# A change to a kernel

A Trainium2 kernel in raw Bass. Each change is traced through the code before it is run; then its result is given, and at the end why.

## The inputs

From the reference program:

~~~python
D_MODEL = 1024
BATCH = 1
SEQ = 512
DEPTH = 1
DEC_BATCH = 8
DEC_SEQ = 4
PAST_LEN = 1024
PAGE_SIZE = 128
D_CONV = D_MODEL // 2
CONV_GROUPS = 8
CONV_W = 3
N_HEADS = 4
HEAD_DK = 64
HEAD_DV = 2 * HEAD_DK
D_ATTN = N_HEADS * HEAD_DV
D_MIX = D_CONV + D_ATTN
D_IN = 3 * D_CONV + 3 * D_ATTN
N_MEM = 256
MEM_HEADS = 4
MEM_DH = D_MODEL // MEM_HEADS
D_FF = 2816
FFN_W = 3
REL_BUCKETS = 32
REL_MAX_EXACT = 16
REL_MAX_DIST = 128
Q_BLOCK = 128
EPS = 1e-6
NEG = -1e30
kernel_name = "hymba_conv_diffattn_decoder_step"
~~~

The reference program's inputs, by name, type and shape:

~~~text
x_prompt: float32 [1, 512, 1024]
x_sample: float32 [8, 4, 1024]
mem_prompt: float32 [1, 256, 1024]
cache_k: float32 [1, 80, 128, 4, 128]
cache_v: float32 [1, 80, 128, 4, 128]
page_table: int32 [8, 8]
state_conv_mix: float32 [1, 8, 2, 512]
state_conv_ffn: float32 [1, 8, 2, 5632]
cache_mem_k: float32 [1, 8, 256, 4, 256]
cache_mem_v: float32 [1, 8, 256, 4, 256]
rel_bias: float32 [32, 4]
norm_mix_w: float32 [1, 1024]
w_in: float32 [1, 1024, 3072]
conv_mix_w: float32 [1, 3, 512]
conv_mix_b: float32 [1, 512]
lambda_q1: float32 [1, 64]
lambda_k1: float32 [1, 64]
lambda_q2: float32 [1, 64]
lambda_k2: float32 [1, 64]
subln_w: float32 [1, 128]
w_out: float32 [1, 1024, 1024]
norm_cross_w: float32 [1, 1024]
norm_mem_w: float32 [1, 1024]
w_cq: float32 [1, 1024, 1024]
w_ckv: float32 [1, 1024, 2048]
w_co: float32 [1, 1024, 1024]
norm_ffn_w: float32 [1, 1024]
w_up: float32 [1, 1024, 5632]
conv_ffn_w: float32 [1, 3, 5632]
conv_ffn_b: float32 [1, 5632]
w_down: float32 [1, 2816, 1024]
norm_final_w: float32 [1024]
~~~

## The kernel

This version passes the check below. Parts that the changes do not touch are left out, as marked.

~~~python
from contextlib import ExitStack
import numpy as np
import concourse.bass as bass
from concourse import mybir
F32 = mybir.dt.float32
F32R = mybir.dt.float32r
I32 = mybir.dt.int32
ALU = mybir.AluOpType
ACT = mybir.ActivationFunctionType
AX = mybir.AxisListType
P = 128
D_MODEL, SEQ, DEC_BATCH, DEC_SEQ, PAST, PAGE = 1024, 512, 8, 4, 1024, 128
D_CONV, HEADS, DK, DV, N_MEM, D_FF, BUCKETS = 512, 4, 64, 128, 256, 2816, 32
# ... lines 14 to 16 left out
KT = D_MODEL // P
CT = D_CONV // P
FT = D_FF // P
HALF_P, HALF_S = SEQ // 2, DEC_BATCH * DEC_SEQ // 2
HALF = HALF_P + HALF_S
TOK = 2 * HALF
BLOCK = [0, P, HALF + HALF_S, HALF + HALF_S + P]
NPAGES = PAST // PAGE
GROUPS, GB = 2, 4
# ... lines 26 to 28 left out
PAGE_RING, C_PAGE_RING = 16, 8
# ... lines 30 to 67 left out
        tiles.append(dict(phase=phase, kind=kind, i=i, weight=weight, row0=row0, kt=rows // P,
                          col=col, first=all(w["phase"] != phase for w in tiles), n=len(tiles)))
# ... lines 70 to 76 left out
        for j, kind in enumerate(("gb", "gc", "u")):
# ... lines 78 to 86 left out
    for phase, kind, i in FFN_ORDER:
# ... lines 88 to 93 left out
TILES = make_tiles()
TILE = {(t["phase"], t["kind"], t["i"]): t["n"] for t in TILES}
def make_schedule():
# ... lines 97 to 108 left out
    tile("in", "q", 3)
    s += [("near",), ("q_blocks",)]
    fill = [("in", "k", h) for h in range(HEADS)] + [("in", "v", h) for h in range(HEADS)]
# ... lines 112 to 137 stand in the diff
    for u in range(len(units) + 4):
        tick = []
        if 0 <= u - 1 < len(units):
# ... lines 141 to 159 left out
    late = []
    for part in plan:
        f = fill.pop(0)
        tile(*f)
        if f[1] == "u":
            part = part + [("conv", f[2]), ("mix", f[2])]
# ... lines 166 to 173 stand in the diff
    for n, step in enumerate(ticks):
        if n == 3:
            s.append(("s_out", 1))
# ... lines 177 to 192 left out
        if step[0] == "p_score":
            s.extend(late[:1])
            late = late[1:]
# ... lines 196 to 216 left out
        if n == 0:
            s.append(("mem_out", KT - 1))
    s.append(("cq_blocks",))
# ... lines 220 to 228 stand in the diff
        if 1 <= j < 9:
            s.append(("c_mix", *units[j - 1]))
        if j < 8:
            s.append(("c_score", *units[j]))
        if 1 <= j < 9:
# ... lines 234 to 247 stand in the diff
            s += [("apply", "up", n - 1), ("squares", n - 1, "x")]
        if n in (4, 6):
            s.append(("state_in", (n - 4) // 2))
    s += [("apply", "up", KT - 1), ("squares", KT - 1, "x")]
    for phase, kind, n in FFN_ORDER:
# ... lines 253 to 273 left out
            break
    return s
SCHEDULE = make_schedule()
# ... lines 277 to 287 stand in the diff
           (0, 1): "F2", (1, 1): "F3", (2, 1): "T0", (3, 1): "T1", (4, 1): "S1"}
Y_ENGINE = {(i, j): "act" if (i + j) % 2 == 0 else "dve" for i in range(5) for j in range(2)}
def number_fills():
    count = dict(S0=0, S1=0, T0=0, T1=0, F0=0, F1=0, F2=0, F3=0)
    out, held = [], {}
    def use(slot):
        count[slot] += 1
        return slot, count[slot] - 1
    for step in SCHEDULE:
        kind = step[0]
        uses = [use(slot) for slot in FILLS.get(kind, [])]
# ... lines 299 to 308 stand in the diff
            uses = uses[:1]
        if kind == "s_pv":
            if step[2] == 0:
                held["s", step[1]] = use("S1")
            uses = [held["s", step[1]]]
        if kind in ("s_new", "s_norm"):
# ... lines 315 to 319 left out
        if kind in ("p_norm", "p_scale"):
# ... lines 321 to 338 left out
        if kind == "state_out":
            uses = [use("T0" if step[1] % 2 == 0 else "T1")]
        latest = {slot: n - 1 for slot, n in count.items()}
# ... lines 342 to 349 stand in the diff
def cross_page(g, cache, kt, b):
    return ((g * 2 + (cache == "v")) * 2 + kt) * GB + b
def build(nc, t):
    ctx = ExitStack()
    with ctx:
        sems = {}
        def sem(name):
            if name not in sems:
                sems[name] = ctx.enter_context(nc.semaphore(name))
            return sems[name]
        def sb(name, shape, dtype=F32, stack=ctx, side=None):
            return stack.enter_context(nc.sbuf_tensor(name, shape, dtype, side=side))
# ... lines 362 to 379 left out
        def lend(area, start, shape):
            n = int(np.prod(shape))
            v = area[:, start:start + n]
            if len(shape) == 1:
                return v
            names = " ".join(f"d{i}" for i in range(len(shape)))
            return v.rearrange(f"p ({names}) -> p {names}", **{f"d{i}": m for i, m in enumerate(shape)})
# ... lines 387 to 389 left out
        right = ExitStack()
        early_pages = [sb(f"early_pages{i}", [P, KT, TOK], F32, right, "right") for i in range(2)]
        right.close()
        right = ExitStack()
        b_hi = sb("b_hi", [P, KT, TOK], F32R, right, "right")
        b_lo = sb("b_lo", [P, KT, TOK], F32R, right, "right")
        right.close()
        right = ExitStack()
        c_hi = sb("c_hi", [P, KT, TOK], F32R, right, "right")
        c_lo = sb("c_lo", [P, KT, TOK], F32R, right, "right")
# ... lines 400 to 406 stand in the diff
        one = ExitStack()
        q_t = sb("q_t", [P, HEADS, TOK], F32, one)
        k_t = sb("k_t", [P, HEADS, TOK], F32, one)
        v_tok = sb("v_tok", [P, 5, HEADS * DV], F32, one)
# ... lines 411 to 418 left out
        turned = sb("turned", [P, 2 * GB * 4 * P], F32, one)
# ... lines 420 to 423 left out
        page_ids = sb("page_ids", [1, DEC_BATCH * NPAGES], I32, one)
        one.close()
        x_tok = lend(pages, 0, (4, D_MODEL))
        p_exp = lend(pages, 0, (2, 2, SEQ))
# ... lines 428 to 434 stand in the diff
        rel = turned[:, 1536 + DIST:1536 + DIST + HEADS]
        mem_tok = lend(turned, 0, (2, D_MODEL))
        mem_t = lend(turned, 2 * D_MODEL, (KT, N_MEM))
        mix_in = v_tok[:, 0, :]
        lams = lend(v_tok[:, 1, :], 0, (4, DK))
        gates = lend(norm_area, 0, (2, TOK))
# ... lines 441 to 446 left out
        k_out = o_sb
# ... lines 448 to 454 left out
        qc_rows = sb("qc_rows", [P, KT, DEC_BATCH, 32], F32, two)
        c_pages = sb("c_pages", [P, C_PAGE_RING, D_MODEL], F32, two)
# ... lines 457 to 474 left out
        proj = [ctx.enter_context(nc.psum_tensor(f"proj{i}", [P, 2, 512], F32)) for i in range(2)]
        score = ctx.enter_context(nc.psum_tensor("score", [P, 2, 512], F32))
        bank = {"S0": score[:, 0, :], "S1": score[:, 1, :]}
        for name in ("T0", "T1"):
            bank[name] = ctx.enter_context(nc.psum_tensor(name, [P, 512], F32))[:, :]
# ... lines 480 to 484 left out
        tile_done = sem("tile_done")
        tile_out = [sem("tile_out0"), sem("tile_out1")]
        full = {s: sem(f"full_{s}") for s in ("S0", "S1", "T0", "T1", "F0", "F1", "F2", "F3")}
        free = {s: sem(f"free_{s}") for s in ("S0", "S1", "T0", "T1", "F0", "F1", "F2", "F3")}
        ready = {ph: sem(f"ready_{ph}") for ph in ("in", "mem", "cq", "up", "final")}
        def page(n):
            slot = n % PAGE_RING
            if slot >= 2 * GB:
                return pages[:, (slot - 2 * GB) * HEADS * DV:(slot - 2 * GB + 1) * HEADS * DV]
            area = early_pages[slot // GB][:, CT:KT, :].rearrange("p a b -> p (a b)")
            return area[:, slot % GB * HEADS * DV:(slot % GB + 1) * HEADS * DV]
        def wait_full(eng, use):
            eng.wait_ge(full[use[0]], use[1] + 1)
# ... lines 498 to 500 left out
        def wait_taken(eng, slot, n):
            eng.wait_ge(free[slot], n + 1)
        def wait_tile_out(eng, n):
            eng.wait_ge(tile_out[n % 2], n // 2 + 1)
        def free_dims(ap, start, dims):
            return bass.AP(ap.tensor, ap.offset + start, [list(ap.ap[0])] + [list(d) for d in dims])
# ... lines 507 to 539 left out
        use_of = {step: uses for step, uses, _ in NUMBERED}
        latest_at = {step: latest for step, _, latest in NUMBERED}
        attn_parts = {s: n for n, s in enumerate(s for s in SCHEDULE if s[0] in ("s_out", "p_out"))}
        LAST = len(TILES) - 1
        block = ctx.enter_context(nc.Block())
        @block.sync
        def _(sp):
            def load_weights(n):
# ... lines 548 to 550 left out
                if n >= W_RING:
                    sp.wait_ge(tile_done, n - W_RING + 1)
                src = t[w["weight"]][0, w["row0"]:w["row0"] + w["kt"] * P, w["col"]:w["col"] + P]
                sp.dma_start(w_raw[:, n % W_RING, 0:w["kt"], :],
                             src.rearrange("(k p) n -> p k n", p=P)).then_inc(w_loaded[n % W_RING], 16)
            def load_self(g, cache, kq):
                src = t["cache_k" if cache == "k" else "cache_v"]
                order = [(b, pg) for b in range(GB) for pg in range(2)]
                if cache == "v":
                    order = [(b, pg) for pg in range(2) for b in range(GB)]
                physical = []
# ... lines 562 to 568 stand in the diff
                    if before < 0:
                        if n == 2 * GB:
                            sp.wait_ge(free["T1"], use_of["x_in", 4][1][1] + 1)
                            sp.wait_ge(free["T0"], use_of["x_in", 4][0][1] + 1)
                    else:
# ... lines 574 to 585 stand in the diff
                for b in range(GB):
                    n = cross_page(g, cache, kt, b)
                    before = n - C_PAGE_RING
# ... lines 589 to 603 stand in the diff
                sp.dma_start(x_tok[:, i, :], xp[:, i, :]).then_inc(sem(f"x_loaded{i}"), 16)
            load_weights(0)
            sp.dma_start(x_tok_s[0:32, :], t["x_sample"].rearrange("b q c -> (b q) c")).then_inc(sem("x_loaded4"), 16)
            sp.dma_start(page_ids[:, :], t["page_table"].rearrange("(o b) n -> o (b n)", o=1)).then_inc(sem("ids_loaded"), 16)
            for n in range(1, 4):
                load_weights(n)
            sp.wait_ge(sem("ids_loaded"), 16)
# ... lines 611 to 614 left out
            for step, uses, latest in NUMBERED:
                kind, arg = step[0], step[1] if len(step) > 1 else None
                if kind == "tile":
                    load_weights(step[1] + 4)
                    if step[1] == TILE["cq", "cq", 0]:
                        sp.wait_ge(tile_done, MEM_FIRST + 1)
                        sp.wait_ge(sem("k_saved"), 128)
                        sp.wait_ge(sem("v_saved"), 32)
                        sp.wait_ge(sem("mix_saved"), 32)
                        load_cross(*cross_loads.pop(0))
                    if step[1] == TILE["cq", "cq", 3]:
                        load_cross(*cross_loads.pop(0))
                    if step[1] == CO_FIRST + 1:
                        sp.wait_ge(tile_done, CO_FIRST + 1)
                        sp.wait_ge(sem("mv_saved"), 16)
                        sp.wait_ge(sem("mk_saved0"), 16 * 4)
# ... lines 631 to 645 stand in the diff
                    for half in range(2):
                        wait_taken(sp, *use_of["y_out", arg, half][0])
                    if arg < 4:
                        sp.dma_start(t["out_y_prompt"][0, arg * P:(arg + 1) * P, :], y_out[arg]
# ... lines 650 to 789 left out
        def _(pe):
            def tile(n, latest, first_half):
# ... lines 792 to 799 left out
                for k in range(middle) if first_half else range(middle, w["kt"]):
# ... lines 801 to 815 left out
                    for a, (wt, act) in enumerate(((w_h, hi), (w_h, lo), (w_l, hi))):
                        for half in range(halves):
                            mm = pe.matmul(proj[n % 2][:, half, 0:width], wt,
# ... lines 819 to 822 left out
            def last_half(half):
# ... lines 824 to 827 left out
                for k in range(TILES[LAST]["kt"]):
# ... lines 829 to 833 left out
                    mm = pe.matmul(out, w_l, hi[:, k, cols], start=False, stop=(k == TILES[LAST]["kt"] - 1))
                mm.then_inc(tile_done if half else sem("last_half_done"), 1)
            def turn(use, parts):
                wait_empty(pe, use)
                for src, col in parts:
                    rows = src.shape[0]
                    width = int(np.prod(src.shape[1:]))
                    mm = pe.transpose(bank[use[0]][0:width, col:col + rows], src, ident[0:rows, 0:rows])
                mm.then_inc(full[use[0]], 1)
            for step, uses, latest in NUMBERED:
# ... lines 844 to 851 left out
                elif kind == "x_in":
                    pe.wait_ge(sem("ident_loaded"), 16)
                    pe.wait_ge(sem(f"x_loaded{arg}"), 16)
                    src = x_tok[:, arg, :] if arg < 4 else x_tok_s[0:32, :]
                    for j in range(2):
                        turn(uses[j], [(src[:, (4 * j + d) * P:(4 * j + d + 1) * P], d * P) for d in range(4)])
                elif kind == "norm":
                    m = norms.index(arg)
                    pe.wait_ge(sem("ones_set"), 1)
                    if arg == "final":
                        wait_empty(pe, uses[0])
                        pe.wait_ge(sem("sums_added"), KT * m + KT - 1)
                        for i in range(5):
                            first = BLOCK[i] if i < 4 else HALF_P
                            pe.wait_ge(sem("last_squared"), 1 if i < 2 else 2)
                            pe.matmul(bank["S0"][:, i:i + 1], sums[:, first:first + P], ones[:, 0:1], start=True, stop=False)
                            mm = pe.matmul(bank["S0"][:, i:i + 1], square[:, 1, first:first + P], ones[:, 0:1],
                                           start=False, stop=True)
                        mm.then_inc(full["S0"], 1)
# ... lines 871 to 877 left out
                elif kind == "bias":
# ... lines 879 to 881 left out
                    pe.matmul(bank["S0"][0:HEADS, 0:DIST], rel[0:BUCKETS + 1, :], onehot[0:BUCKETS + 1, :],
                              start=True, stop=True).then_inc(full["S0"], 1)
                elif kind in ("tile", "half_tile"):
                    tile(arg, latest, kind == "half_tile")
                elif kind in ("k_out", "v_out"):
                    wait_tile_out(pe, TILE["in", kind[0], arg])
                    if kind == "k_out":
                        turn(uses[0], [(block_cols(k_t, arg, i), i * P) for i in range(4)])
                        turn(uses[1], [(block_cols(k_t, arg, 4), 0)])
# ... lines 891 to 924 stand in the diff
                    if len(uses) > 1:
                        wait_empty(pe, uses[1])
                        for h in range(HEADS):
                            mm = pe.matmul(bank["S1"][:, 0:32],
                                           q_rows[:, h, GB * g:GB * g + GB, :].rearrange("p b r -> p (b r)"),
                                           k_t[:, h, HALF_P:HALF + HALF_S], start=(h == 0), stop=(h == HEADS - 1))
                        mm.then_inc(full["S1"], 1)
                elif kind == "s_turn":
                    pe.wait_ge(sem("s_prob"), arg + 1)
                    turn(uses[0], [(s_sb[:, j * P:(j + 1) * P], j * P) for j in range(4)])
                    turn(uses[1], [(s_sb[:, (4 + j) * P:(5 + j) * P], j * P) for j in range(4)])
                    turn(uses[2], [(s_sb[:, PAST:PAST + 32], 0)])
                elif kind == "s_pv":
                    g, kq = step[1:]
                    if kq == 0:
                        wait_empty(pe, uses[0])
                        wait_taken(pe, *use_of["s_turn", g][1])
                        wait_taken(pe, *use_of["s_turn", g][2])
                        pe.wait_ge(sem("s_keys_zero"), 1)
                    for pg in range(2):
                        for b in range(GB):
                            n = self_page(g, "v", kq, b, pg)
                            pe.wait_ge(sem(f"page_loaded{n % PAGE_RING}"), 16 * (n // PAGE_RING + 1))
                            mm = pe.matmul(bank["S1"][32 * b:32 * b + 32, :], s_keys[:, (2 * kq + pg) * GB + b, :],
                                           page(n), start=(kq == 0 and pg == 0), stop=False,
                                           tile_position=(0, 32 * b))
                        mm.then_inc(sem("v_pages_read"), 1)
                elif kind == "s_new":
                    use = use_of["v_out", HEADS - 1][1]
                    wait_taken(pe, *use)
                    for b in range(GB):
                        mm = pe.matmul(bank["S1"][32 * b:32 * b + 32, :], s_keys[0:32, 8 * GB + b, :],
# ... lines 957 to 961 left out
                elif kind == "p_score":
# ... lines 963 to 966 left out
                    for half in range(i // 2 + 1):
                        first = half * HALF_P
                        width = min((i + 1) * P - first, HALF_P)
                        for c in range(2):
# ... lines 971 to 973 left out
                            mm = pe.matmul(bank[uses[c][0]][:, first:first + width], block_cols(q_t[rows, :, :], h, i),
# ... lines 975 to 983 left out
                elif kind == "p_pv":
# ... lines 985 to 991 left out
                    for j in range(i + 1):
                        mm = pe.matmul(bank["T1"][:, h * P:(h + 1) * P], p_keys[:, u % 2, j, :],
# ... lines 994 to 1008 left out
                elif kind == "mem_out":
                    wait_tile_out(pe, TILE["mem", "mem", arg])
                    src = mk_t[:, arg, :] if arg < KT else mv_t[:, arg % 2, :]
                    turn(uses[0], [(src[:, i * P:(i + 1) * P], i * P) for i in range(2)])
                elif kind == "c_score":
                    hp, i = step[1:]
                    if hp == 0 and i == 0:
                        for d in (KT - 2, KT - 1):
                            wait_tile_out(pe, TILE["cq", "cq", d])
                    wait_empty(pe, uses[0])
                    for h2 in range(2):
                        for d in range(2):
                            mm = pe.matmul(bank["S1"][:, h2 * N_MEM:(h2 + 1) * N_MEM],
                                           block_cols(qc_t, 2 * (2 * hp + h2) + d, i),
                                           mk_t[:, 2 * (2 * hp + h2) + d, :], start=(d == 0), stop=(d == 1))
                    mm.then_inc(full["S1"], 1)
                elif kind == "c_turn":
                    hp, i = step[1:]
# ... lines 1027 to 1030 left out
                elif kind == "c_pv":
                    wait_taken(pe, *use_of["mem_out", 2 * KT - 1][0])
                    wait_taken(pe, *use_of["c_turn", 1, 3][0])
                    wait_empty(pe, uses[0])
                    for kt in range(2):
# ... lines 1036 to 1059 stand in the diff
                    pe.wait_ge(sem("cs_prob"), arg + 1)
                    turn(uses[0], [(c_s[:, kt * P:(kt + 1) * P], kt * P) for kt in range(2)])
                elif kind == "cs_pv":
                    g, kt = step[1:]
                    if kt == 0:
                        wait_empty(pe, uses[0])
                        wait_empty(pe, uses[1])
                        wait_taken(pe, *use_of["cs_turn", g][0])
                    for half in range(2):
                        for b in range(GB):
                            n = cross_page(g, "v", kt, b)
                            if half == 0:
                                pe.wait_ge(sem(f"c_page_loaded{n % C_PAGE_RING}"), 16 * (n // C_PAGE_RING + 1))
                            mm = pe.matmul(bank[uses[half][0]][32 * b:32 * b + 32, :], cs_keys[:, kt, 32 * b:32 * b + 32],
                                           c_pages[:, n % C_PAGE_RING, half * 512:(half + 1) * 512], start=(kt == 0), stop=(kt == 1),
                                           tile_position=(0, 32 * b))
                        if kt == 1:
                            mm.then_inc(full[uses[half][0]], 1)
                    if kt == 0:
                        mm.then_inc(sem("cv_pages_read"), 1)
# ... lines 1080 to 1101 left out
        def _(act):
# ... lines 1103 to 1133 left out
            for step, uses, latest in NUMBERED:
# ... lines 1135 to 1147 left out
                elif kind == "x_in":
                    wait_full(act, uses[0])
                    src = quads[uses[0][0]]
# ... lines 1151 to 1223 left out
                elif kind == "bias":
                    wait_full(act, uses[0])
                    act.activation(dist_vec[0:HEADS, :], bank["S0"][0:HEADS, 0:DIST], ACT.Copy).then_inc(free["S0"], 1)
                elif kind == "tile":
# ... lines 1228 to 1233 left out
                    if w["kind"] == "mem":
# ... lines 1235 to 1239 left out
                        act.activation(dst, out[:, 0, 0:N_MEM], ACT.Copy).then_inc(tile_out[arg % 2], 1)
                elif kind == "k_out":
                    wait_full(act, uses[1])
                    if arg:
                        act.wait_ge(sem("k_saved"), 32 * arg)
                    act.activation(k_out_s, bank["T1"][0:32, 0:P], ACT.Copy).then_inc(free["T1"], 1)
                elif kind == "v_out":
# ... lines 1247 to 1256 stand in the diff
                                   ).then_inc(sem("s_exp"), 1)
                elif kind == "s_norm":
                    wait_full(act, uses[0])
# ... lines 1260 to 1266 left out
                    rstd_of(small[:, 9:10], small[:, 8:9], 1.0 / DV).then_inc(sem("s_rstd"), 1)
                    act.wait_ge(sem("s_row_scale"), arg + 1)
                    for h in range(HEADS):
                        cols = slice(h * P, (h + 1) * P)
                        ins = act.activation(o_sb[:, cols], bank["S1"][:, cols], ACT.Copy, scale=small[:, 10 + h:11 + h])
                        ins.then_inc(sem("act_side") if h < HEADS - 1 else free["S1"], 1)
# ... lines 1273 to 1312 left out
                elif kind == "mix_out":
                    wait_full(act, uses[0])
                    act.activation(mix_out[0:18, :], bank["S0"][0:18, :], ACT.Copy).then_inc(free["S0"], 1)
                elif kind == "mem_out":
                    wait_full(act, uses[0])
                    src = bank["T0"][:, 0:N_MEM].rearrange("p (i c) -> p i c", c=P)
                    if arg < KT:
                        if arg >= 2:
                            act.wait_ge(sem(f"mk_saved{arg % 2}"), 16 * (arg // 2))
                        act.activation(m_stage[:, arg % 2, :, :], src, ACT.Copy).then_inc(free["T0"], 1)
# ... lines 1323 to 1325 left out
                elif kind == "c_score":
                    v = 4 * step[1] + step[2]
                    act.wait_ge(sem("c_max"), v + 1)
                    for h2 in range(2):
                        col = 2 * (v % 2) + h2
                        act.activation(c_exp[:, v % 2, h2, :], bank["S1"][:, h2 * N_MEM:(h2 + 1) * N_MEM], ACT.Exp,
                                       bias=c_small[:, col:col + 1], accum_out=c_small[:, 4 + col:5 + col]
                                       ).then_inc(sem("act_side") if h2 == 0 else free["S1"], 1)
# ... lines 1334 to 1343 stand in the diff
                                   ).then_inc(sem("cs_exp"), 1)
                elif kind == "cs_turn":
                    wait_full(act, uses[0])
                    act.activation(cs_keys, bank["T0"][:, 0:N_MEM].rearrange("p (i c) -> p i c", c=P), ACT.Copy
                                   ).then_inc(free["T0"], 1)
                elif kind == "cs_out":
                    wait_full(act, uses[0])
                    ins = act.activation(o_cross[:, 0:512], bank["S0"], ACT.Copy)
                    ins.then_inc(free["S0"], 1)
# ... lines 1353 to 1359 left out
                elif step == ("state_in", 0):
                    wait_full(act, uses[0])
                    act.activation(f_prefix[:, 0:FT, :], bank["T0"][:, 0:FT * 16].rearrange("p (i c) -> p i c", c=16),
                                   ACT.Copy).then_inc(free["T0"], 1)
# ... lines 1364 to 1401 left out
        def _(dve):
# ... lines 1403 to 1434 left out
            for step, uses, latest in NUMBERED:
# ... lines 1436 to 1450 left out
                elif kind == "x_in":
                    wait_full(dve, uses[1])
                    src = quads[uses[1][0]]
# ... lines 1454 to 1563 left out
                elif kind == "conv":
# ... lines 1565 to 1570 left out
                    wait_taken(dve, *use_of["setup_2",][1])
# ... lines 1572 to 1584 left out
                elif kind == "k_out":
                    wait_full(dve, uses[0])
                    if arg:
                        dve.wait_ge(sem("k_saved"), 32 * arg)
                    dve.tensor_copy(k_out, bank["T0"]).then_inc(free["T0"], 1)
# ... lines 1590 to 1602 stand in the diff
                        dve.wait_ge(sem("near_ready"), 2)
                    far = near_s[:, 0:1]
                    if kq < 3:
                        dve.tensor_scalar(s_sb[:, kq * 256:kq * 256 + 256], bank["S0"][:, 0:256], far, None, ALU.add
                                          ).then_inc(free["S0"], 1)
                    else:
                        side(dve.tensor_scalar(s_sb[:, 768:896], bank["S0"][:, 0:P], far, None, ALU.add))
                        dve.tensor_tensor(s_sb[:, 896:1024], bank["S0"][:, P:2 * P], near_s[:, 0:P], ALU.add
                                          ).then_inc(free["S0"], 1)
                        wait_full(dve, uses[1])
                        dve.wait_ge(sem("new_bias_ready"), 8)
                        dve.tensor_tensor(s_sb[:, PAST:PAST + 32], bank["S1"][:, 0:32], new_bias[:, g, :], ALU.add
# ... lines 1615 to 1622 stand in the diff
                    done(dve.tensor_tensor(small[:, 3:4], small[:, 2:3], lam_row[:, :], ALU.mult))
                    dve.tensor_scalar(s_sb, s_sb, small[:, 3:4], None, ALU.mult).then_inc(sem("s_prob"), 1)
                elif kind == "s_turn":
                    for j, use in enumerate(uses[:2]):
                        wait_full(dve, use)
                        src = bank[use[0]].rearrange("p (a r) -> p a r", r=32)
# ... lines 1629 to 1633 left out
                    src = bank["T0"][0:32, 0:P].rearrange("p (a r) -> p a r", r=32)
# ... lines 1635 to 1657 left out
                    dve.scalar_tensor_tensor(out=b_lo[:, CT:KT, cols], in0=quads["T0"], scalar=sub_w[:, 0:1],
                                             in1=b_hi[:, CT:KT, cols].bitcast(F32), op0=ALU.mult,
                                             op1=ALU.subtract).then_inc(free["T0"], 1)
# ... lines 1661 to 1683 left out
                    dve.tensor_tensor(o_blk.rearrange("p (h d) -> p h d", h=HEADS), quads["T1"],
                                      free_dims(small[:, 32:36], 0, [(1, HEADS), (0, DV)]), ALU.mult
                                      ).then_inc(free["T1"], 1)
# ... lines 1687 to 1710 left out
                elif kind == "c_mix":
                    v = 4 * step[1] + step[2]
                    wait_taken(dve, *use_of["c_score", step[1], step[2]][0])
                    r = c_small[:, 8 + 2 * (v % 2):10 + 2 * (v % 2)]
                    done(dve.reciprocal(r, c_small[:, 4 + 2 * (v % 2):6 + 2 * (v % 2)]))
                    for h2 in range(2):
                        e = c_exp[:, v % 2, h2, :]
                        ins = dve.tensor_scalar(e, e, r[:, h2:h2 + 1], None, ALU.mult)
                        side(ins) if h2 == 0 else ins.then_inc(sem("c_prob"), 1)
                elif kind == "c_turn":
                    wait_full(dve, uses[0])
                    hp, i = step[1:]
                    dve.tensor_copy(c_keys[:, 4 * hp:4 * hp + 4, i * P:(i + 1) * P], quads["T0"]).then_inc(free["T0"], 1)
                elif kind == "c_pv":
# ... lines 1725 to 1734 stand in the diff
                        wait_full(dve, uses[0])
                        dve.tensor_copy(c_s[:, kt * P:(kt + 1) * P], bank["S0"][:, 0:P]).then_inc(free["S0"], 1)
                elif kind == "cs_soft":
                    wait_taken(dve, *use_of["ck_score", arg, 1, 1][0])
# ... lines 1739 to 1742 left out
                elif kind == "cs_out":
                    wait_full(dve, uses[1])
                    dve.tensor_copy(o_cross[:, 512:1024], bank["T1"]).then_inc(free["T1"], 1)
# ... lines 1746 to 1758 left out
                    dve.tensor_copy(f_prefix[:, FT:2 * FT, :], bank["T1"][:, 0:FT * 16].rearrange("p (i c) -> p i c", c=16)
                                    ).then_inc(free["T1"], 1)
# ... lines 1761 to 1783 left out
                elif kind == "state_out":
                    if arg % 2:
                        wait_full(dve, uses[0])
                        dve.tensor_copy(f_rows[0:18, arg * 512:(arg + 1) * 512], bank["T1"][0:18, :]).then_inc(free["T1"], 1)
                elif kind == "last_half":
                    half, out = arg, proj[LAST % 2][:, arg, 0:HALF]
                    dve.wait_ge(tile_done if half else sem("last_half_done"), LAST + 1 if half else 1)
# ... lines 1791 to 1799 left out
_OUTS = [("y_prompt", (1, SEQ, D_MODEL)), ("y_sample", (DEC_BATCH, DEC_SEQ, D_MODEL)),
         ("k_prompt", (1, 1, SEQ, HEADS, 2 * DK)), ("v_prompt", (1, 1, SEQ, HEADS, DV)),
         ("k_sample", (1, DEC_BATCH, DEC_SEQ, HEADS, 2 * DK)), ("v_sample", (1, DEC_BATCH, DEC_SEQ, HEADS, DV)),
# ... lines 1803 to 1814 stand in the diff
    for name, a in given.items():
        arrays[f"in_{name}"] = a
        t[name] = nc.dram_tensor(f"in_{name}", a.shape, mybir.dt.from_np(a.dtype), kind="ExternalInput").ap()
    for name, shape in _OUTS:
        t[f"out_{name}"] = nc.dram_tensor(f"out_{name}", shape, F32, kind="ExternalOutput").ap()
# ... lines 1820 to 1823 left out
~~~

## The check

Each version is built for the chip and then run in the instruction-level simulator with its race detector on. The run must end, and the outputs must be finite and agree with the reference within bounds. A version can fail by a data race, a semaphore race, a deadlock, NaN or inf, wrong values, a read of memory that it has not written, or a refusal by the build. The simulator fills memory that was never written with NaN and refuses most reads of bytes that still belong to an earlier tile.

## Change 1, to the kernel above

~~~diff
--- before.py
+++ after.py
@@ -112,26 +112,18 @@
     fill += [("in", kind, c) for c in range(CT) for kind in ("gb", "gc", "u")]
     after = {("in", "k", h): [("k_out", h)] for h in range(HEADS)}
     after |= {("in", "v", h): [("v_out", h)] for h in range(HEADS)}
-    def turns(g, kq, hp, behind=None):
-        steps = []
-        for j in range(2):
-            steps.append(("k_turn", g, kq, hp, j))
-            if behind:
-                steps.append(("k_score", g, *behind, j))
-        return steps
     def keys(g, kq):
-        return turns(g, kq, 0, (kq - 1, 1) if kq else None) + turns(g, kq, 1, (kq, 0))
-    def scores(g, kq, hp):
-        return [("k_score", g, kq, hp, j) for j in range(2)]
+        return [("k_score", g, kq, h) for h in range(HEADS)]
     plan = [keys(0, kq) for kq in range(4)]
-    plan.append(scores(0, 3, 1) + turns(1, 0, 0) + turns(1, 0, 1) + [("s_soft", 0)])
-    plan.append([("s_turn", 0)] + scores(1, 0, 0) + [("s_pv", 0, 0)])
+    plan[3].append(("s_soft", 0))
+    plan.append(keys(1, 0))
+    plan.append([("s_turn", 0), ("s_pv", 0, 0)])
     plan.append([("s_pv", 0, 1)] + keys(1, 1))
     plan.append([("s_pv", 0, 2)] + keys(1, 2))
-    plan.append([("s_pv", 0, 3), ("s_new", 0)] + keys(1, 3) + [("s_norm", 0)])
-    plan.append(scores(1, 3, 1) + [("s_soft", 1)])
-    plan.append([("s_turn", 1), ("s_pv", 1, 0), ("s_pv", 1, 1)])
-    plan.append([("s_pv", 1, 2), ("s_out", 0), ("s_pv", 1, 3), ("s_new", 1), ("s_norm", 1)])
+    plan.append([("s_pv", 0, 3), ("s_new", 0)] + keys(1, 3) + [("s_norm", 0), ("s_soft", 1)])
+    plan.append([("s_turn", 1), ("s_pv", 1, 0)])
+    plan.append([("s_pv", 1, 1), ("s_pv", 1, 2)])
+    plan.append([("s_out", 0), ("s_pv", 1, 3), ("s_new", 1), ("s_norm", 1)])
     units = [(i, h) for i in range(SEQ // P) for h in range(HEADS)]
     half_at, fill_at = range(3, 17, 2), range(4, 18, 2)
     ticks = []
@@ -166,8 +158,7 @@
         if ("s_new", 0) in part:
             part = late + part
         else:
-            at = len(part) - 1 if part[-1][0] == "k_score" else 0
-            part = part[:at] + late + part[at:]
+            part = late + part
         late = list(after.get(f, []))
         s.extend(part)
     ticks.insert(0, "fill")
@@ -220,9 +211,7 @@
     units = [(hp, i) for hp in range(2) for i in range(4)]
     parts = []
     for g in range(GROUPS):
-        for kt in range(2):
-            parts += [[("ck_turn", g, kt, 0)], [("ck_score", g, kt, 0), ("ck_turn", g, kt, 1)],
-                      [("ck_score", g, kt, 1)]]
+        parts += [[("ck_score", g, kt, dh)] for kt in range(2) for dh in range(2)]
         parts[-1].append(("cs_soft", g))
         parts += [[("cs_turn", g), ("cs_pv", g, 0)], [("cs_pv", g, 1), ("cs_out", g)]]
     for j, part in enumerate(parts):
@@ -234,14 +223,15 @@
             s.append(("c_turn", *units[j - 1]))
         scores = [step for step in part if step[0] == "ck_score"]
         s += scores
+        if 8 <= j < 12:
+            s.append(("c_pv", 2 * j - 16))
         if 1 <= j < 9:
             s.append(("mem_out", KT + j - 1))
         if j < 8:
             tile("mem", "mem", KT + j)
         s += [step for step in part if step not in scores]
-        if 8 <= j < 15:
-            s.append(("c_pv", j - 8))
-    s.append(("c_pv", KT - 1))
+        if 8 <= j < 12:
+            s.append(("c_pv", 2 * j - 15))
     for n in range(KT):
         tile("co", "add", n)
         if n:
@@ -277,11 +267,11 @@
 HALVED = {step[1] for step in SCHEDULE if step[0] == "half_tile"}
 FILLS = {
     "setup": ["T0"], "setup_2": ["T0", "T1"], "norm": ["S0", "S1"], "bias": ["S0"],
-    "k_out": ["T0", "T1"], "v_out": ["T0", "T1"], "k_turn": ["T0", "T1"],
+    "k_out": ["T0", "T1"], "v_out": ["T0", "T1"],
     "s_turn": ["T0", "T1", "T0"], "p_score": ["S0", "S1"], "p_turn": ["T0"],
     "s_out": ["T0"], "p_out": ["T0"],
     "mem_in": ["S0", "S1", "S0", "S1"], "mix_out": ["S0"], "mem_out": ["T0"], "c_score": ["S1"],
-    "c_turn": ["T0"], "c_pv": ["S1"], "ck_turn": ["T0", "T1"] * 2,
+    "c_turn": ["T0"], "c_pv": ["S1"],
     "cs_turn": ["T0"],
 }
 Y_BANKS = {(0, 0): "T0", (1, 0): "T1", (2, 0): "S1", (3, 0): "F0", (4, 0): "F1",
@@ -299,10 +289,10 @@
         if kind == "x_in":
             uses = [use(slot) for slot in (("T0", "T1"), ("S0", "S1"))[step[1] % 2]]
         if kind == "k_score":
-            if step[3:] == (0, 0):
+            if step[3] == 0:
                 held["k"] = use("S0")
             uses = [held["k"]]
-            if step[2:] == (3, 1, 1):
+            if step[2:] == (3, 3):
                 uses.append(use("S1"))
         if kind == "norm" and step[1] in ("mem", "final"):
             count["S1"] -= 1
@@ -342,8 +332,8 @@
         out.append((step, uses, latest))
     return out
 NUMBERED = number_fills()
-PAGE_GROUPS = [(step[1], "k" if step[0] == "k_turn" else "v", step[2]) for step in SCHEDULE
-               if (step[0] == "k_turn" and step[3:] == (0, 0)) or step[0] == "s_pv"]
+PAGE_GROUPS = [(step[1], "k" if step[0] == "k_score" else "v", step[2]) for step in SCHEDULE
+               if (step[0] == "k_score" and step[3] == 0) or step[0] == "s_pv"]
 def self_page(g, cache, kq, b, pg):
     first = PAGE_GROUPS.index((g, cache, kq)) * 2 * GB
     return first + (pg * GB + b if cache == "v" else 2 * b + pg)
@@ -400,7 +390,6 @@
         right.close()
         right = ExitStack()
         c_keys = sb("c_keys", [P, HEADS * 2, SEQ], F32, right, "right")
-        c_turned = sb("c_turned", [P, GB, 4 * P], F32, right, "right")
         right.close()
         d_hi = sb("d_hi", [P, KT, TOK], F32R, ctx, "right")
         d_lo = sb("d_lo", [P, KT, TOK], F32R, ctx, "right")
@@ -428,7 +417,6 @@
         p_keys = lend(pages, 2048, (2, 4, P))
         o_blk = lend(pages, 3072, (HEADS * DV,))
         o_sq = lend(pages, 3584, (HEADS * DV,))
-        k_turned = lend(turned, 0, (2, GB, 4 * P))
         x_tok_s = lend(turned, 0, (D_MODEL,))
         packed = lend(turned, D_MODEL, (3, P))
         onehot = lend(turned, 1536, (DIST,))
@@ -562,7 +550,7 @@
                 for b, pg in order:
                     slot = (4 * g + b) * NPAGES + 2 * kq + pg
                     physical.append(sp.value_load(page_ids[0:1, slot:slot + 1], min_val=0,
-                                                  max_val=src.shape[1] - 1))
+                                                  max_val=src.shape[0] - 1))
                 for (b, pg), phys in zip(order, physical):
                     n = self_page(g, cache, kq, b, pg)
                     before = n - PAGE_RING
@@ -574,12 +562,11 @@
                         j, rest = divmod(before, 2 * GB)
                         bg, bc, bq = PAGE_GROUPS[j]
                         if bc == "k":
-                            use = use_of["k_turn", bg, bq, 1, rest // 4][rest // 2 % 2]
+                            use = use_of["k_score", bg, bq, HEADS - 1][0]
                             sp.wait_ge(full[use[0]], use[1] + 1)
                         else:
                             sp.wait_ge(sem("v_pages_read"), (bg * 4 + bq) * 2 + rest // GB + 1)
-                    sp.dma_start(page(n),
-                                 src[0, bass.ds(phys, 1), :, :, :].rearrange("a r h d -> (a r) (h d)")
+                    sp.dma_start(page(n), src[bass.ds(phys, 1), :, :].rearrange("a p c -> (a p) c")
                                  ).then_inc(sem(f"page_loaded{n % PAGE_RING}"), 16)
             def load_cross(g, cache, kt):
                 src = t["cache_mem_k" if cache == "k" else "cache_mem_v"]
@@ -589,15 +576,14 @@
                     if before >= 0:
                         bg, bv, bk = before // 16, before // 8 % 2, before // 4 % 2
                         if not bv:
-                            use = use_of["ck_turn", bg, bk, 1][b]
+                            use = use_of["ck_score", bg, bk, 1][0]
                             sp.wait_ge(full[use[0]], use[1] + 1)
                         elif bk == 0:
                             sp.wait_ge(sem("cv_pages_read"), bg + 1)
                         else:
                             use = use_of["cs_pv", bg, 1][1]
                             sp.wait_ge(full[use[0]], use[1] + 1)
-                    sp.dma_start(c_pages[:, n % C_PAGE_RING, :],
-                                 src[0, 4 * g + b, kt * P:(kt + 1) * P, :, :].rearrange("r h d -> r (h d)")
+                    sp.dma_start(c_pages[:, n % C_PAGE_RING, :], src[4 * g + b, kt, :, :]
                                  ).then_inc(sem(f"c_page_loaded{n % C_PAGE_RING}"), 16)
             xp = t["x_prompt"][0].rearrange("(i p) c -> p i c", p=P)
             for i in range(4):
@@ -631,15 +617,15 @@
                         sp.wait_ge(sem("mk_saved1"), 16 * 4)
                         sp.dma_start(f_rows[0:16, :], t["state_conv_ffn"][0].rearrange("b w c -> (b w) c")
                                      ).then_inc(sem("f_rows_loaded"), 16)
-                if (kind == "k_turn" and step[3:] == (0, 0)) or kind == "s_pv":
+                if (kind == "k_score" and step[3] == 0) or kind == "s_pv":
                     if self_loads:
                         load_self(*self_loads.pop(0))
-                if step == ("k_score", 1, 3, 1, 1):
+                if step == ("k_score", 1, 3, 3):
                     use = uses[0]
                     sp.wait_ge(full[use[0]], use[1] + 1)
                     sp.dma_start(mem_tok, t["mem_prompt"][0].rearrange("(i p) c -> p i c", p=P)
                                  ).then_inc(sem("mem_loaded"), 16)
-                if (kind == "ck_turn" and step[3] == 0) or kind == "cs_pv":
+                if (kind == "ck_score" and step[3] == 0) or kind == "cs_pv":
                     if cross_loads:
                         load_cross(*cross_loads.pop(0))
                 if kind == "y_out" and step[2] == 1:
@@ -891,34 +877,18 @@
                     else:
                         turn(uses[0], [(block_cols(gates, arg % 2, i), i * P) for i in range(4)])
                         turn(uses[1], [(block_cols(gates, arg % 2, 4), 0)])
-                elif kind == "k_turn":
-                    g, kq, hp, pair = step[1:]
-                    for j in range(2):
-                        b = 2 * pair + j
-                        if hp == 0:
-                            for pg in range(2):
-                                n = self_page(g, "k", kq, b, pg)
-                                pe.wait_ge(sem(f"page_loaded{n % PAGE_RING}"), 16 * (n // PAGE_RING + 1))
-                        parts = []
-                        for h2 in range(2):
-                            for pg in range(2):
-                                n = self_page(g, "k", kq, b, pg)
-                                h = 2 * hp + h2
-                                parts.append((page(n)[:, h * P:(h + 1) * P], (2 * h2 + pg) * P))
-                        turn(uses[j], parts)
                 elif kind == "k_score":
-                    g, kq, hp, h2 = step[1:]
-                    if hp == 0 and h2 == 0:
+                    g, kq, h = step[1:]
+                    if h == 0:
                         pe.wait_ge(sem("q_rows_ready"), 2 * HEADS)
                         wait_empty(pe, uses[0])
-                    half = (4 * g + kq) * 2 + hp
-                    for pair in range(2):
-                        for use in use_of["k_turn", g, kq, hp, pair]:
-                            wait_taken(pe, *use)
-                    h = 2 * hp + h2
                     for b in range(GB):
+                        first = self_page(g, "k", kq, b, 0)
+                        if h == 0:
+                            for n in (first, first + 1):
+                                pe.wait_ge(sem(f"page_loaded{n % PAGE_RING}"), 16 * (n // PAGE_RING + 1))
                         mm = pe.matmul(bank["S0"][32 * b:32 * b + 32, 0:2 * P], q_rows[:, h, GB * g + b, :],
-                                       k_turned[:, half % 2, b, h2 * 2 * P:(h2 + 1) * 2 * P],
+                                       free_dims(page(first), h * P, [(HEADS * P, 2), (1, P)]),
                                        start=(h == 0), stop=(h == HEADS - 1), tile_position=(0, 32 * b))
                     if h == HEADS - 1:
                         mm.then_inc(full["S0"], 1)
@@ -1036,24 +1006,20 @@
                         mm = pe.matmul(bank["S1"], mv_tok[:, kt, arg * P:(arg + 1) * P], c_keys[:, arg // 2 * 2 + kt, :],
                                        start=(kt == 0), stop=(kt == 1))
                     mm.then_inc(full["S1"], 1)
-                elif kind == "ck_turn":
-                    g, kt, dh = step[1:]
-                    for b in range(GB):
-                        n = cross_page(g, "k", kt, b)
-                        pe.wait_ge(sem(f"c_page_loaded{n % C_PAGE_RING}"), 16 * (n // C_PAGE_RING + 1))
-                        turn(uses[b], [(c_pages[:, n % C_PAGE_RING, (4 * dh + d) * P:(4 * dh + d + 1) * P], d * P) for d in range(4)])
                 elif kind == "ck_score":
                     g, kt, dh = step[1:]
                     if dh == 0:
                         pe.wait_ge(sem("qc_rows_ready"), KT)
                         wait_empty(pe, uses[0])
-                    for use in use_of["ck_turn", g, kt, dh][2:]:
-                        wait_taken(pe, *use)
-                    for d in range(4):
                         for b in range(GB):
-                            mm = pe.matmul(bank["S0"][32 * b:32 * b + 32, 0:P], qc_rows[:, 4 * dh + d, GB * g + b, :],
-                                           c_turned[:, b, d * P:(d + 1) * P], start=(dh == 0 and d == 0),
-                                           stop=(dh == 1 and d == 3), tile_position=(0, 32 * b))
+                            n = cross_page(g, "k", kt, b)
+                            pe.wait_ge(sem(f"c_page_loaded{n % C_PAGE_RING}"), 16 * (n // C_PAGE_RING + 1))
+                    for d in range(4 * dh, 4 * dh + 4):
+                        for b in range(GB):
+                            slot = cross_page(g, "k", kt, b) % C_PAGE_RING
+                            mm = pe.matmul(bank["S0"][32 * b:32 * b + 32, 0:P], qc_rows[:, d, GB * g + b, :],
+                                           c_pages[:, slot, d * P:(d + 1) * P], start=(d == 0), stop=(d == KT - 1),
+                                           tile_position=(0, 32 * b))
                     if dh == 1:
                         mm.then_inc(full["S0"], 1)
                 elif kind == "cs_turn":
@@ -1247,10 +1213,6 @@
                     wait_full(act, uses[1])
                     act.activation(v_tok[0:32, 4, arg * P:(arg + 1) * P], bank["T1"][0:32, 0:P], ACT.Copy
                                    ).then_inc(free["T1"], 1)
-                elif kind == "k_turn":
-                    half = (4 * step[1] + step[2]) * 2 + step[3]
-                    wait_full(act, uses[0])
-                    act.activation(k_turned[:, half % 2, 2 * step[4], :], bank["T0"], ACT.Copy).then_inc(free["T0"], 1)
                 elif kind == "s_soft":
                     act.wait_ge(sem("s_max"), arg + 1)
                     act.activation(s_sb, s_sb, ACT.Exp, bias=small[:, 0:1], accum_out=small[:, 1:2]
@@ -1334,10 +1296,6 @@
                 elif kind == "c_pv":
                     wait_full(act, uses[0])
                     act.activation(prompt(a_hi[:, arg, :]), by_half(bank["S1"]), ACT.Copy).then_inc(sem("cross_hi"), 1)
-                elif kind == "ck_turn":
-                    for b in (0, 2):
-                        wait_full(act, uses[b])
-                        act.activation(c_turned[:, b, :], bank["T0"], ACT.Copy).then_inc(free["T0"], 1)
                 elif kind == "cs_soft":
                     act.wait_ge(sem("cs_max"), arg + 1)
                     act.activation(c_s, c_s, ACT.Exp, bias=c_small[:, 16:17], accum_out=c_small[:, 17:18]
@@ -1590,13 +1548,9 @@
                 elif kind == "v_out":
                     wait_full(dve, uses[0])
                     dve.tensor_copy(v_tok[:, 0:4, arg * P:(arg + 1) * P], quads["T0"]).then_inc(free["T0"], 1)
-                elif kind == "k_turn":
-                    half = (4 * step[1] + step[2]) * 2 + step[3]
-                    wait_full(dve, uses[1])
-                    dve.tensor_copy(k_turned[:, half % 2, 2 * step[4] + 1, :], bank["T1"]).then_inc(free["T1"], 1)
                 elif kind == "k_score":
-                    g, kq, hp, h2 = step[1:]
-                    if (hp, h2) != (1, 1):
+                    g, kq, h = step[1:]
+                    if h < HEADS - 1:
                         continue
                     wait_full(dve, uses[0])
                     if g == 0 and kq == 0:
@@ -1615,8 +1569,8 @@
                                           ).then_inc(free["S1"], 1)
                 elif kind == "s_soft":
                     settle()
-                    wait_taken(dve, *use_of["k_score", arg, 3, 1, 1][0])
-                    wait_taken(dve, *use_of["k_score", arg, 3, 1, 1][1])
+                    for use in use_of["k_score", arg, 3, HEADS - 1]:
+                        wait_taken(dve, *use)
                     dve.tensor_reduce(small[:, 0:1], s_sb, AX.X, ALU.max, negate=True).then_inc(sem("s_max"), 1)
                     dve.wait_ge(sem("s_exp"), arg + 1)
                     done(dve.reciprocal(small[:, 2:3], small[:, 1:2]))
@@ -1725,10 +1679,6 @@
                     dve.wait_ge(sem("cross_hi"), arg + 1)
                     dve.tensor_tensor(prompt(a_lo[:, arg, :]), by_half(bank["S1"]),
                                       prompt(a_hi[:, arg, :]).bitcast(F32), ALU.subtract).then_inc(free["S1"], 1)
-                elif kind == "ck_turn":
-                    for b in (1, 3):
-                        wait_full(dve, uses[b])
-                        dve.tensor_copy(c_turned[:, b, :], bank["T1"]).then_inc(free["T1"], 1)
                 elif kind == "ck_score":
                     g, kt, dh = step[1:]
                     if dh == 1:
@@ -1803,12 +1753,20 @@
          ("conv_mix_prompt", (1, 1, 2, D_CONV)), ("conv_mix_sample", (1, DEC_BATCH, 2, D_CONV)),
          ("conv_ffn_prompt", (1, 1, 2, 2 * D_FF)), ("conv_ffn_sample", (1, DEC_BATCH, 2, 2 * D_FF)),
          ("mem_k", (1, 1, N_MEM, HEADS, MEM_DH)), ("mem_v", (1, 1, N_MEM, HEADS, MEM_DH))]
+def laid_out(inputs):
+    a = {name: np.asarray(v) for name, v in inputs.items()}
+    a["cache_k"] = a["cache_k"][0].transpose(0, 3, 2, 1).reshape(-1, P, HEADS * P)
+    a["cache_v"] = a["cache_v"][0].reshape(-1, P, HEADS * DV)
+    k = a["cache_mem_k"][0].reshape(DEC_BATCH, 2, P, KT, P)
+    a["cache_mem_k"] = k.transpose(0, 1, 4, 3, 2).reshape(DEC_BATCH, 2, P, D_MODEL)
+    a["cache_mem_v"] = a["cache_mem_v"][0].reshape(DEC_BATCH, 2, P, D_MODEL)
+    return {name: np.ascontiguousarray(v) for name, v in a.items()}
 def kernel(**inputs):
     import concourse.bacc as bacc
     from concourse.bass_utils import run_bass_kernel_spmd
     nc = bacc.Bacc("TRN2", target_bir_lowering=False, num_devices=1)
     arrays, t = {}, {}
-    given = {name: np.ascontiguousarray(a) for name, a in inputs.items()}
+    given = laid_out(inputs)
     given["const_ident"] = np.eye(P, dtype=np.float32)
     given["const_onehot"] = bucket_onehot()
     given["const_rows"] = row_columns()
~~~

### Trace

1. Hunks in order.
- `turns`/`scores` go; `keys(g, kq)` becomes four `k_score` steps. The plan parts are regrouped: `s_soft` moves, and `k_score(1,3,*)` now precedes `s_norm 0`.
- Late-step insertion: `late` always goes in front.
- Cross phase: `ck_turn` goes, giving 6 parts per group and 12 in all. One `c_pv` of each pair moves before `mem_out`, two per j for j 8..11.
- FILLS: the `k_turn` and `ck_turn` uses of T0/T1 go. The `k_score` holds are rekeyed.
- `PAGE_GROUPS` is keyed on `k_score`. `c_turned` and `k_turned` go.
- SP: `max_val` uses `shape[0]`, source shapes change, and reuse waits look at `full` of `k_score`/`ck_score`. The `mem_tok` trigger is renamed.
- PE: the turns go; scores read `page(first)` and `c_pages` directly. ACT and DVE drop the turn copies; the DVE `k_score` test becomes `h < HEADS - 1`.
- `laid_out` transposes the caches on the host.

2. Host layout. Is the key page right? The old source indexing `src[0, page, r, h, d]` gives axes (page, r, h, d) after `[0]`. `transpose(0, 3, 2, 1)` gives (page, d, h, r), reshaped to [page, 128, 512] with column h*128+r. Partition d is the contraction dimension that `q_rows[:, h, ...]` needs. For the memory, (b, kt, r, d-tile, d) under `transpose(0,1,4,3,2)` gives (b, kt, d, d-tile, r), and `ck_score` takes columns d*P. Both match.

3. Does `free_dims(page(first), h * P, [(HEADS * P, 2), (1, P)])` reach the second page? For keys n = first+2b+pg with first a multiple of 8, so a pair is even/odd. Slots 0,1 and 2,3 lie in `early_pages[0]` at 0, 512, 1024, 1536 of 4*544 = 2176 floats; slots 4..7 are in the second area. Slots 8..15 are consecutive 512-float runs of `pages`. Stride 512 is the next page every time, and the largest column read is 512+3*128+127 = 1023 from the pair's start. The moving size is 256 columns, within a bank.

4. Page reuse. `load_self` waits for `full` of `k_score(bg,bq,3)`. That increment sits on the last matmul, and the Trainium skill's TensorE page says matmuls complete in program order, so every head's read is over. The cross pages wait on `full` of `ck_score(bg,bk,1)`, the last reader. Both close.

5. `mem_tok` overwrites `turned[0:2048]`. With `k_turned` gone, the remaining readers are `x_tok_s`, `packed`, `onehot` and `rel`, used by early PE steps such as `bias`. The load waits for `full["S0"]` of `k_score(1,3,3)`, issued after them on the PE. Closed as far as printed.

6. S1 around `s_norm 0`. The new part is `s_pv(0,3), s_new 0, k_score(1,3,0..3), s_norm 0, s_soft 1`. S1 is held from `s_pv(0,0)`. At `k_score(1,3,3)` the PE does `wait_empty(pe, uses[1])` for the next S1 fill, so it needs the free of the held one. That free is made by ACT in `s_norm`, `ins.then_inc(... free["S1"], 1)`, after `act.wait_ge(sem("s_row_scale"), arg + 1)`. Meanwhile the DVE, at `k_score(1,3,3)`, sits in `wait_full(dve, uses[1])`. If `s_row_scale` 1 comes from the DVE's `s_norm` branch, that branch is after this wait and a cycle closes: DVE on PE, PE on ACT, ACT on DVE. The line that increments `s_row_scale` is left out, so another engine could supply it. In the old plan `k_score(1,3,1,1)` came one part after `s_norm 0`, so the cycle was absent. Strong suspicion, not settled by print.

7. Cross schedule at j = 8. There `1 <= j < 9` holds and j < 8 does not. The order appended is `c_mix(units[7])`, `c_turn(units[7])`, any `ck_score`, then `c_pv(2*8-16 = 0)`, then `mem_out(KT+7 = 15)`, the rest of the part, and `c_pv(1)`.

8. What does the PE wait for in `c_pv(0)`? The first line of the branch, with no condition on `arg`, is `wait_taken(pe, *use_of["mem_out", 2 * KT - 1][0])`. 2*KT-1 = 15, so this is the T0 fill of exactly `mem_out 15`. With that fill numbered n, the wait is `free["T0"] >= n + 1`.

9. Can the count be reached otherwise? `free["T0"]` rises once per consumed T0 fill, and fills 0..n-1 give n. The (n+1)th comes from a consumer that first does `wait_full(act, uses[0])`, i.e. `full["T0"] >= n+1`. That increment is on the last transpose of `turn(uses[0], ...)` in the PE's own `mem_out 15` branch, one step later in the same instruction stream. The PE is stuck in front of it. Later T0 fills are later on the PE still. In the old order `c_pv(0)` stood at the end of j = 8, behind `mem_out 15`, so the wait could be met.

10. Does the neighbouring wait matter? `use_of["c_turn", 1, 3][0]` is `c_turn(units[7])`, appended before `c_pv(0)` at j = 8; it is fine. At j = 9..11 both `c_pv` steps would be fine too. Only j = 8 is misplaced.

11. Remaining places. Group sequence for S0 in `ck_score`: dh 0 at j = 0, dh 1 at j = 1, with only S1/T0 uses between, so the held bank is not taken. DVE `s_soft` waits over both uses of `k_score(arg,3,3)`: two entries, matching the numbering. No other early fault appears: SBUF use shrinks, and the new operand is F32 like the old one.

12. Weighing. Values, layout and page order hold. The S1 cycle of step 6 is likely and would be met first; the self-wait of steps 7 to 9 is certain on every schedule from printed lines. Both end the same way: the forecast is that the run never ends.

Verdict before the run: it deadlocks (chance of passing: 2 in 100).

### Result

The version failed with a data race.

~~~text
RaceCondition: Single-core race (core 0)
READ(k_t) without proper synchronization with prior op WRITE(k_t) which is DVE instruction #55, but this READ is only synchronized with DVE instructions through #53.
Prior Instruction I-11894 : DVE TensorTensor wait:S[tile_done]>=8 out=[dt.float32@k_t_set+1632:[[2176, 128], [1, 544]]] in=[dt.float32@proj1_set:[[1024, 128], [512, 2], [1, 272]], dt.float32@rstd_set:[[544, 128], [1, 544]]] op=AluOpType.mult  update:S[tile_out1]++1
Current Instruction I-3339 :  PE Matmult out=[dt.float32@score_set+512:[[1024, 128], [1, 32]]] in=[dt.float32@k_t_set+1888:[[2176, 128], [1, 32]], dt.float32@q_rows_set+768:[[1024, 128], [1, 128]]] start_tensor_calc=False stop_tensor_calc=True tile_size=(128, 128) tile_position=(0, 0)  update:S[full_S1]++1
~~~

## Trying a fix

The PE read at `k_t_set+1888` (3*544+256) is head 3 of the `S1` matmuls; the DVE writes head 3 in tile 7, `tile_done>=8`. `k_score(0,3,3)` now follows tile ("in","k",3) directly, while `k_out 3`, with the `tile_out` wait, comes one part later. The regrouped plan set this off. The repair is that wait before the read. The regrouping misplaced three more steps. `keys(1, 0)` makes the DVE overwrite `s_sb[:, 0:256]` before `s_turn 0` transposes it. Steps 7 to 9 found `c_pv(0)` ahead of `mem_out 15`. Step 6's `S1` cycle is likely, since the line incrementing `s_row_scale` is left out. Moving the single steps keeps the direct key reads.

~~~diff
--- before.py
+++ after.py
@@ -117,9 +117,9 @@
     plan = [keys(0, kq) for kq in range(4)]
     plan[3].append(("s_soft", 0))
-    plan.append(keys(1, 0))
-    plan.append([("s_turn", 0), ("s_pv", 0, 0)])
+    plan.append(keys(1, 0)[:-1])
+    plan.append([("s_turn", 0)] + keys(1, 0)[-1:] + [("s_pv", 0, 0)])
     plan.append([("s_pv", 0, 1)] + keys(1, 1))
     plan.append([("s_pv", 0, 2)] + keys(1, 2))
-    plan.append([("s_pv", 0, 3), ("s_new", 0)] + keys(1, 3) + [("s_norm", 0), ("s_soft", 1)])
+    plan.append([("s_pv", 0, 3), ("s_new", 0), ("s_norm", 0)] + keys(1, 3) + [("s_soft", 1)])
     plan.append([("s_turn", 1), ("s_pv", 1, 0)])
     plan.append([("s_pv", 1, 1), ("s_pv", 1, 2)])
@@ -224,8 +224,8 @@
         scores = [step for step in part if step[0] == "ck_score"]
         s += scores
+        if 1 <= j < 9:
+            s.append(("mem_out", KT + j - 1))
         if 8 <= j < 12:
             s.append(("c_pv", 2 * j - 16))
-        if 1 <= j < 9:
-            s.append(("mem_out", KT + j - 1))
         if j < 8:
             tile("mem", "mem", KT + j)
@@ -894,4 +894,5 @@
                         mm.then_inc(full["S0"], 1)
                     if len(uses) > 1:
+                        wait_tile_out(pe, TILE["in", "k", HEADS - 1])
                         wait_empty(pe, uses[1])
                         for h in range(HEADS):
~~~

The PE waits for `tile_out1` at 4, which the DVE reaches at a step before its own `k_score(0,3,3)`, so no cycle arises. Heads 0 to 2 are covered by the earlier `k_out` waits. `S0` stays held from `k_score(1,0,0)` across one tile, with only `T0` and `T1` fills between. The moved steps break both waits that could never be met. The left-out aliases of `a_hi` and the shorter reuse distances remain the main risk; a pass is more likely than not. Chance of passing: 77 in 100.

The patched version passed the check.

The pass bears out the wait for head 3. It does not prove the moves one by one, and the patched version was not run on a chip. The patch cures the race. It gives up `c_pv(0)` ahead of `mem_out 15` and splits `keys(1, 0)`. "follows tile ("in","k",3) directly": `k_out 2` and `k_score(0,3,0..2)` stand between. "both waits that could never be met": for `S1` this rests on the left-out `s_row_scale` line.

## Why change 1 failed

The rule comes from the message and from the Trainium skill's architecture overview: engines run independently, and unsynchronized access to the same memory is a real hazard. Before the change, `scores(0, 3, 1)` opened the next part with `k_out 3` in front of it, so the wait in the PE's `k_out` branch protected the read. A chip could read stale or partly written keys; not run.

For `s_sb` the rule is that a buffer shared by both groups may be refilled only after the last read of the values it still holds in the bytes that are written.

The trace in hindsight. Step 11 went wrong with "No other early fault appears". No step followed the read `k_t[:, h, HALF_P:HALF + HALF_S]` to its producer. Step 1 listed the regrouped parts and that `late` always goes in front, but the order was never run by hand. Placing `tile("in", "k", 3)`, `late` and `plan[3]` in order would have shown no wait for head 3.

A second miss was the place of `keys(1, 0)` before `("s_turn", 0)`. Step 12's "Values, layout and page order hold" was false for the values, since group 0's probabilities in `s_sb` could be overwritten. In the patched version `s_turn 0` stands before the last step of `keys(1, 0)`, the only one at which the DVE writes.

Steps 7 to 9 hold by the printed lines, though that hang comes later in the program than the reported race and was not run. In the patched version `c_pv(0)` follows `mem_out 15`. The likely S1 cycle of step 6 is also gone, since `s_norm 0` now precedes `keys(1, 3)`.

To carry over. When a schedule change moves a consumer into the same part as its producer tile, or removes steps between them, place the steps in issue order and find, for each operand read by another engine, the wait that still stands before the read. Do the same for buffers reused by the next group, such as `s_sb`.
